# A change to a kernel

A Trainium2 kernel in raw Bass for eight cores. Each change is traced through the code before it is run; then its result is given, and at the end why.

## The inputs

From the reference program:

~~~python
D_MODEL = 1024
BATCH = 8
SEQ = 4096
DEPTH = 1
DA_HEADS = 4
DA_HEAD_DIM = 64
DA_V_DIM = 2 * DA_HEAD_DIM
DA_WIDTH = DA_HEADS * DA_V_DIM
QK_WIDTH = DA_HEADS * 2 * DA_HEAD_DIM
FT_GROUPS = 4
FT_GROUP_DIM = 128
FT_WIDTH = FT_GROUPS * FT_GROUP_DIM
MIX_WIDTH = DA_WIDTH + FT_WIDTH
IN_PROJ_WIDTH = 2 * QK_WIDTH + DA_WIDTH + FT_WIDTH
D_FF = 2816
CONV_WIDTH = 3
Q_BLOCK = 128
EPS = 1e-6
SUBLN_EPS = 1e-5
def setup_inputs(seed: int = 0) -> dict:
    key = jax.random.key(seed)
    ks = jax.random.split(key, 16)
    f32 = jnp.float32
    nrm = lambda k, shape, s: (jax.random.normal(k, shape, f32) * s)
    return {
        "x": jax.random.normal(ks[0], (BATCH, SEQ, D_MODEL), f32),
        "g_mix": 1.0 + nrm(ks[1], (DEPTH, D_MODEL), 0.02),
        "w_in": nrm(ks[2], (DEPTH, D_MODEL, IN_PROJ_WIDTH), D_MODEL ** -0.5),
        "lambda_q1": nrm(ks[3], (DEPTH, DA_HEAD_DIM), 0.1),
        "lambda_k1": nrm(ks[4], (DEPTH, DA_HEAD_DIM), 0.1),
        "lambda_q2": nrm(ks[5], (DEPTH, DA_HEAD_DIM), 0.1),
        "lambda_k2": nrm(ks[6], (DEPTH, DA_HEAD_DIM), 0.1),
        "g_subln": 1.0 + nrm(ks[7], (DEPTH, DA_V_DIM), 0.02),
        "w_ft": nrm(ks[8], (DEPTH, FT_GROUPS, FT_GROUP_DIM, FT_GROUP_DIM), FT_GROUP_DIM ** -0.5),
        "w_out": nrm(ks[9], (DEPTH, MIX_WIDTH, D_MODEL), MIX_WIDTH ** -0.5),
        "g_ffn": 1.0 + nrm(ks[10], (DEPTH, D_MODEL), 0.02),
        "w_up": nrm(ks[11], (DEPTH, D_MODEL, 2 * D_FF), D_MODEL ** -0.5),
        "w_conv": nrm(ks[12], (DEPTH, CONV_WIDTH, 2 * D_FF), CONV_WIDTH ** -0.5),
        "b_conv": nrm(ks[13], (DEPTH, 2 * D_FF), 0.01),
        "w_down": nrm(ks[14], (DEPTH, D_FF, D_MODEL), D_FF ** -0.5),
        "g_final": 1.0 + nrm(ks[15], (D_MODEL,), 0.02),
    }
~~~

## The kernel

This version passes the check below. Parts that the changes do not touch are left out, as marked.

~~~python
import math
from contextlib import ExitStack
import numpy as np
import concourse.bass as bass
import concourse.mybir as mybir
from concourse.bass_utils import run_bass_kernel_spmd
F32 = mybir.dt.float32
BF16 = mybir.dt.bfloat16
F16 = mybir.dt.float16
I32 = mybir.dt.int32
AF = mybir.ActivationFunctionType
ALU = mybir.AluOpType
AX = mybir.AxisListType
S_LEN = 4096
D = 1024
NT = S_LEN // 128
KC = D // 128
NH = 4
DFF = 2816
# ... lines 20 to 24 left out
PI_IN = 3.1415925
FT_NORM = 1.0 / math.sqrt(4096.0 * 128.0)
def build_program():
    nc = bass.Bass("TRN2", target_bir_lowering=False, dynamic_dma_scratch_size=8192)
    def dr(n, shp, dt=F32, kind="ExternalInput"):
        return nc.dram_tensor(n, shp, dt, kind=kind).ap()
    x_d = dr("x", [S_LEN, D])
    gmix_d = dr("g_mix", [D])
    win_d = dr("w_in", [D, 2048])
    lq1_d, lk1_d, lq2_d, lk2_d = (dr(n, [64]) for n in ("lambda_q1", "lambda_k1", "lambda_q2", "lambda_k2"))
    gsub_d = dr("g_subln", [128])
    wft_d = dr("w_ft", [4, 128, 128])
    wout_d = dr("w_out", [D, D])
    gffn_d = dr("g_ffn", [D])
    wup_d = dr("w_up", [D, 2 * DFF])
    wconv_d = dr("w_conv", [3, 2 * DFF])
    bconv_d = dr("b_conv", [2 * DFF])
    wdn_d = dr("w_down", [DFF, D])
    gfin_d = dr("g_final", [D])
    y_d = dr("y", [S_LEN, D], F32, "ExternalOutput")
# ... lines 45 to 50 stand in the diff
    def at(name, shape, dt, off):
        return nc.alloc_sbuf_tensor_at(name, shape, dt, offset=SB0 + off)
    with ExitStack() as st:
        def sem(name):
            return st.enter_context(nc.semaphore(name))
        mixT = at("mixT", [128, 8, S_LEN], BF16, MIX_O)
        ident = at("ident", [128, 128], BF16, CON_O)
        gsub = at("gsub", [128, 128], F32, CON_O + 256)
        wcv = at("wcv", [128, 4, 2 * NCH], F32, CON_O + 768)
        lams = at("lams", [128, 8], F32, CON_O + 1472)
        nbias = at("nbias", [128, 1], F32, CON_O + 1504)
# ... lines 62 to 68 left out
        T2 = at("T2", [128, 64], BF16, CON_O + 1856)
        R2 = at("R2", [128, 4], I32, CON_O + 1984)
        win_sb = mixT[:, 0:4, :].rearrange("p a (b n) -> p (a b) n", n=2048)
        QT = at("QT", [128, NH, S_LEN], BF16, QT_O)
        KT = at("KT", [128, NH, S_LEN], BF16, KT_O)
# ... lines 74 to 79 left out
        X_O, H_O, E_O = R_O + 40384, R_O + 56768, R_O + 77248
# ... lines 81 to 83 left out
        hT = [at("hT%d" % i, [128, KC, 512], BF16, H_O + 8192 * i) for i in range(2)]
        xn = [at("xn%d" % i, [128, D], BF16, E_O + 2048 * i) for i in range(2)]
        Di = at("Di", [128, 2, 256], I32, E_O + 4096)
        lamt = at("lamt", [128, 4, 64], F32, E_O + 6144)
        row_i = at("row_i", [128, 64], I32, E_O + 7168)
        row = at("row", [128, 64], F32, E_O + 7424)
        kp_i = at("kp_i", [128, 128], I32, E_O + 7680)
        kp = at("kp", [128, 128], F32, E_O + 8192)
        offt = at("offt", [128, 128], F32, E_O + 8704)
        iota_i = at("iota_i", [128, 128], I32, E_O + 9216)
        Rcol = at("Rcol", [128, 60], I32, E_O + 9728)
        part_i = at("part_i", [128, 1], I32, E_O + 9984)
        pcol = at("pcol", [128, 1], F32, E_O + 10016)
        ricol = at("ricol", [128, 1], F32, E_O + 10048)
        p64_i = at("p64_i", [128, 1], I32, E_O + 10080)
        p64 = at("p64", [128, 1], F32, E_O + 10112)
        offc = at("offc", [128, 3], F32, E_O + 10144)
        wfs = [at("wfs%d" % i, [128, 2, 128], F32, QT_O + 8192 * i + 7168) for i in range(2)]
        WC = at("WC", [128, 256], F32, QT_O + 2 * 8192 + 7168)
# ... lines 103 to 108 stand in the diff
        Zb = [at("Zb0", [128, 512], BF16, X_O + 13952), at("Zb1", [128, 512], BF16, E_O + 8192)]
        Yb = [at("Yb0", [128, 512], BF16, X_O + 14976), at("Yb1", [128, 512], BF16, E_O + 7168)]
        Eb = at("Eb", [128, 3, 2, 512], BF16, E_O)
        on_t = at("on_t", [128, 4, 128], BF16, E_O + 6144)
        Y2 = [at("Y2_%d" % i, [128, 8, 512], BF16, KT_O + 8192 * i) for i in range(3)]
        NX1 = 7
        Wout = at("Wout", [128, KC, D], BF16, QT_O)
        wup = [at("wup%d" % i, [128, 2, KC, 128], BF16, QT_O + 16384 + 4096 * i) for i in range(3)]
        xn2 = [at("xn2_%d" % i, [128, D], BF16, QT_O + 28672 + 2048 * i) for i in range(2)]
        x1 = at("x1", [128, NX1, D], F32, KT_O)
        gffn = at("gffn", [128, D], F32, KT_O + 28672)
# ... lines 120 to 125 left out
        pa = st.enter_context(nc.psum_tensor("pa", [128, 1024], F32))
        pb = st.enter_context(nc.psum_tensor("pb", [128, 1024], F32))
        pc = st.enter_context(nc.psum_tensor("pc", [128, 1536], F32))
        N_CONST = 5 * 16
        SC128 = 2.0 * PI_IN / 128.0
        SC64 = 2.0 * PI_IN / 64.0
        SC4096 = 2.0 * PI_IN / 4096.0
        s_wupc, s_wdnc, s_woutc, s_wcv = sem("w_upcast"), sem("w_dncast"), sem("w_outcast"), sem("w_conv")
# ... lines 134 to 139 stand in the diff
        s_y2 = [sem("d_y2_%d" % i) for i in range(3)]
        def evicted(n):
            sp, oi = divmod(n, 12)
            if on_scalar(oi):
                return s_evA, 4 * sp + oi // 2 + 1
            return s_evD, 8 * sp + (oi // 2 + 1 if oi < 8 else oi - 8 + 5)
        def on_scalar(oi):
# ... lines 147 to 165 stand in the diff
            s_gm = sem("a_gm")
            s_ident = sem("a_ident")
            s_sq, s_var, s_ln, s_rstd = sem("a_sq"), sem("a_var"), sem("a_ln"), sem("a_rstd")
            s_tr, s_hT, s_v = sem("a_tr"), sem("a_hT"), sem("a_v")
            def a_sync(e):
                def load_x(t):
                    if t >= NX:
                        e.wait_ge(s_xnA, t - NX + 1)
# ... lines 174 to 179 stand in the diff
                for i, ld in enumerate((lq1_d, lk1_d, lq2_d, lk2_d)):
                    e.dma_start(out=lamt[:, i, :], in_=ld.partition_broadcast(128)).then_inc(s_const, 16)
                for i in range(2):
# ... lines 183 to 210 stand in the diff
                for n in range(2):
                    e.wait_ge(*evicted(12 * n))
                    for c in range(2):
# ... lines 214 to 219 stand in the diff
            def a_tensor(e):
                e.wait_ge(s_ident, 1)
                for sp in range(NSP + 1):
                    for tt in range(4):
                        t = sp * 4 + tt
                        if sp < NSP:
                            e.wait_ge(s_xnA, t + 1)
                            if t >= 1:
                                e.wait_ge(s_hT, t)
                            for kc in range(KC):
                                ins = e.transpose(pt[:, kc * 128:(kc + 1) * 128], xn[t % 2][:, kc * 128:(kc + 1) * 128], ident[:])
                            ins.then_inc(s_tr, 1)
                        if sp > 0:
                            hs = (sp - 1) % 2
                            for oi in range(tt * 3, tt * 3 + 3):
                                n = (sp - 1) * 12 + oi
                                bank = n % 3
                                col0 = (0, 512, 1536)[oi // 4] + oi % 4 * 128
                                if oi == 0:
                                    e.wait_ge(s_hT, 4 * sp)
                                if sp == 1 and oi % 4 == 0:
                                    e.wait_ge(s_win[(0, 1, 3)[oi // 4]], 16)
                                if n >= 3:
                                    e.wait_ge(*evicted(n - 3))
                                for kc in range(KC):
                                    ins = e.matmul(pc[:, bank * 512:(bank + 1) * 512], lhsT=win_sb[:, kc, col0:col0 + 128], rhs=hT[hs][:, kc, :], start=(kc == 0), stop=(kc == KC - 1))
                                ins.then_inc(s_proj, 1)
                        if t == 28:
                            e.wait_ge(s_sin, 2)
                            e.wait_ge(s_wfs, 32)
                            for g in range(4):
                                pg = pa if g < 2 else pb
                                for ri in range(2):
                                    c0 = 512 + g % 2 * 256 + ri * 128
                                    ins = e.matmul(pg[:, c0:c0 + 128], lhsT=WC[:, ri * 128:(ri + 1) * 128], rhs=wfs[g // 2][:, g % 2, :], start=True, stop=True)
                            ins.then_inc(s_gm2, 1)
# ... lines 256 to 262 stand in the diff
                            for kc in range(KC):
                                ins = e.matmul(pv[:, 0:512], lhsT=hT[sp % 2][:, kc, tt * 128:(tt + 1) * 128], rhs=win_sb[:, kc, 1024:1536], start=(kc == 0), stop=(kc == KC - 1))
                            ins.then_inc(s_v, 1)
            def a_scalar(e):
                def statistics(t):
                    c = t % 4
                    e.wait_ge(s_x[t % NX], 16 * (t // NX + 1))
                    if t >= 4:
                        e.wait_ge(s_xnA, t - 3)
# ... lines 272 to 276 left out
                    e.wait_ge(s_ln, t + 1)
                    e.activation(out=ssq[:, c:c + 1], in_=ssq[:, c:c + 1], func=AF.Exp, scale=-0.5).then_inc(s_rstd, 1)
                statistics(0)
                for sp in range(NSP + 1):
                    for tt in range(4):
                        t = sp * 4 + tt
                        if t + 1 < NT:
                            statistics(t + 1)
# ... lines 285 to 295 stand in the diff
                                for q in range(2):
                                    e.activation(out=fpm[:, h, q, :], in_=R2f[:], func=AF.Exp, scale=SLOPES[h] * (1 if q == 0 else -1))
                        if sp < NSP:
                            e.wait_ge(s_tr, t + 1)
# ... lines 300 to 305 stand in the diff
                                if on_scalar(oi):
                                    e.wait_ge(s_proj, n + 1)
# ... lines 308 to 314 stand in the diff
                    e.wait_ge(s_sq, t + 1)
                    e.tensor_scalar(out=ssq[:, c:c + 1], in0=ssq[:, c:c + 1], scalar1=1.0 / D, scalar2=EPS, op0=ALU.mult, op1=ALU.add).then_inc(s_var, 1)
                    e.wait_ge(s_rstd, t + 1)
                    if t >= 2:
                        e.wait_ge(s_tr, t - 1)
                    e.scalar_tensor_tensor(out=xn[t % 2][:], in0=xt[t % NX][:], scalar=ssq[:, c:c + 1], in1=gmix[:], op0=ALU.mult, op1=ALU.mult).then_inc(s_xnA, 1)
                def constants(part):
                    if part == 0:
                        e.wait_ge(s_iotaB, 1)
                        e.tensor_copy(out=R2f[:], in_=R2[:]).then_inc(s_pre, 1)
                        e.tensor_copy(out=ident16[:], in_=ident[:])
                    elif 1 <= part <= NH:
                        h = part - 1
                        e.tensor_scalar(out=colb[:, h, 0:30], in0=Rcol[:, 0:30], scalar1=SLOPES[h], scalar2=None, op0=ALU.mult)
                        e.tensor_scalar(out=colb[:, h, 30:60], in0=Rcol[:, 30:60], scalar1=-SLOPES[h], scalar2=None, op0=ALU.mult)
                    elif 5 <= part <= 4 + NH:
                        h = part - 5
                        e.tensor_scalar(out=Bt[:, h, :, :], in0=Di[:], scalar1=0.0, scalar2=-16.0 * SLOPES[h], op0=ALU.max, op1=ALU.mult)
                    elif part == 10:
                        e.wait_ge(s_const, N_CONST)
                        e.tensor_scalar(out=gsub[:], in0=gsub[:], scalar1=1.0 - LAMBDA_INIT, scalar2=None, op0=ALU.mult)
                        e.tensor_tensor(out=lamt[:, 0, :], in0=lamt[:, 0, :], in1=lamt[:, 1, :], op=ALU.mult).then_inc(s_lam, 1)
                        e.tensor_tensor(out=lamt[:, 2, :], in0=lamt[:, 2, :], in1=lamt[:, 3, :], op=ALU.mult).then_inc(s_lam, 1)
                    elif part == 11:
# ... lines 339 to 372 stand in the diff
                            e.tensor_scalar(out=G[:, 2 * i:2 * i + 2, :].rearrange("p g n -> p (g n)"), in0=pg[:, 512:1024], scalar1=FT_NORM, scalar2=None, op0=ALU.mult).then_inc(s_G, 1)
# ... lines 374 to 407 stand in the diff
            s_num, s_nrm, s_ot, s_ss, s_var, s_ln, s_rstd, s_on = (sem("b_" + n) for n in ("num", "nrm", "ot", "ss", "var", "ln", "rstd", "on"))
            ptf = pt[:].bitcast(F32)
            blocks = [(h, r) for h in range(NH) for r in range(8)]
            steps = [(n, h, r, kt) for n, (h, r) in enumerate(blocks) for kt in range(NT)]
            F0 = 24
            def group_of(n, r, kt):
                return 2 * n + (1 if kt >= 4 * r + 2 else 0)
            def closes(r, kt):
# ... lines 416 to 439 left out
            def acc_ap(idx):
                o0 = (idx // 3) * 512 + (idx % 3) * 129
                return pc[:, o0:o0 + 129]
            def oul(t, idx):
                return Oul[:, t, idx // 3, (idx % 3) * 129:(idx % 3) * 129 + 129]
            def oul_rows(i0):
                return Oul[:, 0, :, :].rearrange("p b v -> p (b v)")[:, i0 * 129:(i0 + 4) * 129].rearrange("p (j v) -> p j v", j=4)[:, :, 0:128]
            def out_cols(m):
# ... lines 448 to 453 stand in the diff
                    e.wait_ge(s_pte, use_no[("y", b)] + 1)
                    e.dma_start(out=y_s[b, :, :], in_=Yb[b % 2][:]).then_inc(s_yst[b % 2], 16)
                for i in range(2):
                    e.wait_ge(s_yst[i], 16 * 32)
                src = y_s.rearrange("b (r k) c -> r b k c", r=2)
                for q in range(8):
                    if q < 3:
                        e.wait_ge(s_qk, 8 * NT * (q + 1))
# ... lines 462 to 480 left out
            def b_tensor(e):
# ... lines 482 to 506 left out
                                e.wait_ge(s_oev, 3 * (g - 1) + idx // 3 + 1)
                            ins = e.matmul(acc_ap(idx), lhsT=Eb[:, si % 3, c, j * 128:(j + 1) * 128], rhs=VA[:, kt, h, :], start=(opens and idx % 3 == 0), stop=(closes(r, kt) and idx in (2, 5, 7)))
                            if closes(r, kt) and idx in (2, 5):
                                ins.then_inc(s_avb, 1)
                    ins.then_inc(s_av, 1)
                def unit(kind, i):
                    e.wait_ge(s_pte, use_no[(kind, i)])
                    if kind == "z":
                        for g in range(4):
# ... lines 516 to 521 stand in the diff
                        e.wait_ge(s_y2[q % 3], 32 * (q // 3 + 1))
                        for k in range(8):
                            ins = e.matmul(ptf[:, k * 64:(k + 1) * 64], lhsT=Y2[q % 3][:, k, g * 128:(g + 1) * 128], rhs=T2[:], start=(k == 0), stop=(k == 7))
                    ins.then_inc(s_ptf, 1)
                e.wait_ge(s_evA, 4 * NSP)
                e.wait_ge(s_evD, 8 * NSP)
                e.wait_ge(s_vev, NT)
                e.wait_ge(s_qz, 2)
# ... lines 530 to 536 stand in the diff
                    if unit_at(n, r, kt):
                        unit(*unit_at(n, r, kt))
                    av(si)
                    if kt == TURN and n >= 1:
                        turn(e, n - 1)
            def b_scalar(e):
                def rstd(m):
                    e.wait_ge(s_var, m + 1)
# ... lines 545 to 553 stand in the diff
                    e.wait_ge(s_qk, si + 1)
                    if si >= 3:
                        e.wait_ge(s_av, si - 2)
                    e.activation(out=Eb[:, si % 3, :, :].rearrange("p c n -> p (c n)"), in_=ps[:, 0:1024], func=AF.Exp, bias=colb[:, h, a + 28:a + 29], scale=0.125).then_inc(s_exp, 1)
                    if kt == 22 and n >= 1:
                        rstd(n - 1)
                rstd(len(blocks) - 1)
            def combine_part(e, m, part):
                h, r = blocks[m]
                if part == 0:
                    e.wait_ge(s_oev, 6 * (m + 1))
                    for idx in range(8):
                        e.tensor_scalar(out=oul(0, idx), in0=oul(0, idx), scalar1=fpm[:, h, 0, idx % 4:idx % 4 + 1], scalar2=None, op0=ALU.mult).then_inc(s_num, 1)
                elif part == 1:
                    for idx in range(8):
                        e.wait_ge(s_num, 16 * m + idx + 1)
                        e.scalar_tensor_tensor(out=oul(0, idx), in0=oul(1 + m % 2, idx), scalar=fpm[:, h, 1, idx % 4:idx % 4 + 1], in1=oul(0, idx), op0=ALU.mult, op1=ALU.add).then_inc(s_num, 1)
                elif part == 2:
# ... lines 572 to 574 left out
                    for idx in range(8):
                        e.tensor_scalar(out=oul(0, idx)[:, 0:128], in0=oul(0, idx)[:, 0:128], scalar1=rden[:, idx:idx + 1], scalar2=None, op0=ALU.mult).then_inc(s_nrm, 1)
                else:
                    e.wait_ge(s_nrm, 9 * (m + 1))
                    e.scalar_tensor_tensor(out=oul_rows(0), in0=oul_rows(4), scalar=lams[:, 4:5], in1=oul_rows(0), op0=ALU.mult, op1=ALU.add).then_inc(s_ot, 1)
                    e.wait_ge(s_ot, m + 1)
                    for j in range(4):
                        o_j = oul(0, j)[:, 0:128]
                        e.scalar_tensor_tensor(out=oul(0, 4 + j)[:, 0:128], in0=o_j, scalar=1.0, in1=o_j, op0=ALU.mult, op1=ALU.mult, accum_out=ssb[:, j:j + 1]).then_inc(s_ss, 1)
                    e.wait_ge(s_ss, 4 * (m + 1))
                    e.tensor_scalar(out=ssb[:], in0=ssb[:], scalar1=1.0 / 128, scalar2=SUBLN_EPS, op0=ALU.mult, op1=ALU.add).then_inc(s_var, 1)
            def combine(e, m):
                for part in range(4):
                    combine_part(e, m, part)
            def scaled_rows(e, m):
# ... lines 590 to 592 left out
                for j in range(4):
                    e.scalar_tensor_tensor(out=on_t[:, j, :], in0=oul(0, j)[:, 0:128], scalar=ssb[:, j:j + 1], in1=gsub[:], op0=ALU.mult, op1=ALU.mult).then_inc(s_on, 1)
# ... lines 595 to 597 left out
                e.tensor_copy(out=mixT[:, h, r * 512:(r + 1) * 512], in_=pt[:, 0:512]).then_inc(s_pte, 1)
            def b_vector(e):
                def unit_out(kind, i):
                    e.wait_ge(s_ptf, use_no[(kind, i)] + 1)
                    if kind == "z":
                        e.tensor_copy(out=Zb[i % 2][:], in_=ptf).then_inc(s_pte, 1)
                    elif kind == "y":
                        if i >= 2:
                            e.wait_ge(s_yst[i % 2], 16 * (i // 2))
# ... lines 607 to 613 stand in the diff
                        g = group_of(n, r, kt)
                        if kt == NT - 1:
                            t = 0
                            if n >= 1:
                                e.wait_ge(s_on, 4 * n)
                        else:
                            t = 1 + n % 2
                            if n >= 2:
                                e.wait_ge(s_num, 16 * (n - 1))
# ... lines 623 to 631 left out
                    if n >= 1:
                        for part, place in enumerate(combine_places(r)):
                            if kt == place:
                                combine_part(e, n - 1, part)
# ... lines 636 to 640 left out
        def mlp(steps, blocks, uses, use_no, turn_last, combine, scaled_rows, rows_out):
            NB = 8
            HU = 2 * NCH
            s_x = [sem("f_xin%d" % i) for i in range(NX1)]
            s_y = [sem("f_y%d" % i) for i in range(NX1)]
            s_wup = [sem("f_wup%d" % i) for i in range(3)]
            s_outp, s_x1, s_sq, s_var, s_ln, s_rstd, s_xn = (sem("f_" + n) for n in ("outp", "x1", "sq", "var", "ln", "rstd", "xn"))
            s_tr, s_h2T, s_edge = sem("f_tr"), sem("f_h2T"), sem("f_edge")
            s_up, s_ctr, s_cnv, s_silu, s_aT = sem("f_up"), sem("f_ctr"), sem("f_cnv"), sem("f_silu"), sem("f_aT")
            s_down, s_res, s_sqE, s_varE, s_lnE, s_rstdE, s_yn = (sem("f_" + n) for n in ("down", "res", "sqE", "varE", "lnE", "rstdE", "yn"))
# ... lines 651 to 656 left out
            def f_sync(e):
                def load_wup(n):
                    if n >= 3:
                        e.wait_ge(s_up, 2 * (n - 2))
                    e.dma_start(out=wup[n % 3][:].rearrange("p a k c -> p (a k c)"), in_=wup_s[n % NCH, :, :]).then_inc(s_wup[n % 3], 16)
# ... lines 662 to 673 left out
                e.wait_ge(s_wupc, 16 * 2 * KC)
# ... lines 675 to 701 left out
            def f_pool(e):
# ... lines 703 to 706 left out
                for u in range(NB * NCH):
# ... lines 708 to 712 left out
                    e.tensor_tensor(out=aT[:, i, :], in0=tgv[u % 3][:, 0, :, :].rearrange("p h n -> p (h n)"), in1=tgv[u % 3][:, 1, :, :].rearrange("p h n -> p (h n)"), op=ALU.mult).then_inc(s_aT, 1)
            def f_tensor(e):
                def out_proj(T):
# ... lines 716 to 718 left out
                    for half in range(2):
                        for kc in range(KC):
                            ins = e.matmul(pp[:, half * 512:(half + 1) * 512], lhsT=mixT[:, kc, T * 128:(T + 1) * 128], rhs=Wout[:, kc, half * 512:(half + 1) * 512], start=(kc == 0), stop=(kc == KC - 1))
                    ins.then_inc(s_outp, 1)
                def turn(T):
# ... lines 724 to 728 left out
                    for kc in range(KC):
                        ins = e.transpose(pt[:, kc * 128:(kc + 1) * 128], xn2[T % 2][:, kc * 128:(kc + 1) * 128], ident[:])
                    ins.then_inc(s_tr, 1)
                def up(b, i, gv):
# ... lines 733 to 738 left out
                    for half in range(2):
                        if i == 0 and gv == 0:
                            e.wait_ge(s_h2T, 4 * b + 3 if half == 0 else min(4 * b + 5, NT))
                        lo, hi = b * 512 + half * 256 - 1, b * 512 + half * 256 + 257
# ... lines 743 to 746 left out
                        for kc in range(KC):
                            ins = e.matmul(pp[:, half, o:o + hi - lo], lhsT=wup[ck % 3][:, gv, kc, :], rhs=mixT[:, kc, lo:hi], start=(kc == 0), stop=(kc == KC - 1))
                    ins.then_inc(s_up, 1)
                def down(g):
# ... lines 751 to 753 left out
                    for half in range(2):
                        for i in range(NCH):
                            if j == 0 and half == 0:
                                e.wait_ge(s_aT, b * NCH + i + 1)
                            ins = e.matmul(pc[:, half * 512:(half + 1) * 512], lhsT=aT[:, i, j * 128:(j + 1) * 128], rhs=Wdn[:, i, half * 512:(half + 1) * 512], start=(i == 0), stop=(i == NCH - 1))
# ... lines 759 to 793 left out
            def f_scalar(e):
                def square(T):
# ... lines 796 to 803 left out
                    e.activation(out=ssF[:, c:c + 1], in_=ssF[:, c:c + 1], func=AF.Exp, scale=-0.5).then_inc(s_rstd, 1)
                def transposed(T):
                    e.wait_ge(s_tr, T + 1)
                    e.activation(out=mixT[:, :, T * 128:(T + 1) * 128], in_=pt[:].rearrange("p (k m) -> p k m", k=KC), func=AF.Copy).then_inc(s_h2T, 1)
                def final_rstd(g):
# ... lines 809 to 816 left out
                    e.activation(out=ssE[:, j:j + 1], in_=ssE[:, j:j + 1], func=AF.Exp, scale=-0.5).then_inc(s_rstdE, 1)
# ... lines 818 to 826 left out
                for b in range(NB):
                    for i in range(NCH):
# ... lines 829 to 831 left out
                        for gv in range(2):
                            ch = i + gv * NCH
                            e.wait_ge(s_up, 2 * u + gv + 1)
                            e.activation(out=tgv[u % 3][:, gv, :, :], in_=banks(2 * i + gv)[:, :, 1:257], func=AF.Identity, scale=wcv[:, 1, ch:ch + 1], bias=wcv[:, 3, ch:ch + 1]).then_inc(s_ctr, 1)
# ... lines 836 to 847 left out
            def f_vector(e):
                def residual(T):
# ... lines 850 to 853 left out
                    e.tensor_tensor(out=xs, in0=xs, in1=pp[:], op=ALU.add).then_inc(s_x1, 1)
                def normed(T):
# ... lines 856 to 858 left out
                    e.tensor_scalar(out=ssF[:, c:c + 1], in0=ssF[:, c:c + 1], scalar1=1.0 / D, scalar2=EPS, op0=ALU.mult, op1=ALU.add).then_inc(s_var, 1)
                    e.wait_ge(s_rstd, T + 1)
                    e.scalar_tensor_tensor(out=xn2[T % 2][:], in0=xs, scalar=ssF[:, c:c + 1], in1=gffn[:], op0=ALU.mult, op1=ALU.mult).then_inc(s_xn, 1)
# ... lines 862 to 877 left out
                for b in range(NB):
                    e.wait_ge(s_edge, 3 if b < NB - 1 else 6)
                    for i in range(NCH):
                        u = b * NCH + i
                        for gv in range(2):
                            n = 2 * u + gv
                            ch = i + gv * NCH
                            dst = tgv[u % 3][:, gv, :, :]
                            src = banks(2 * i + gv)
                            e.wait_ge(s_ctr, n + 1)
                            e.scalar_tensor_tensor(out=dst, in0=src[:, :, 0:256], scalar=wcv[:, 0, ch:ch + 1], in1=dst, op0=ALU.mult, op1=ALU.add).then_inc(s_cnv, 1)
                            e.wait_ge(s_cnv, 2 * n + 1)
                            e.scalar_tensor_tensor(out=dst, in0=src[:, :, 2:258], scalar=wcv[:, 2, ch:ch + 1], in1=dst, op0=ALU.mult, op1=ALU.add).then_inc(s_cnv, 1)
# ... lines 891 to 894 left out
                    for j in range(4):
# ... lines 896 to 898 left out
                        e.tensor_tensor(out=xs, in0=xs, in1=pc[:, 0:1024], op=ALU.add).then_inc(s_res, 1)
# ... lines 900 to 905 left out
                        e.tensor_scalar(out=ssE[:, j:j + 1], in0=ssE[:, j:j + 1], scalar1=1.0 / D, scalar2=EPS, op0=ALU.mult, op1=ALU.add).then_inc(s_varE, 1)
# ... lines 907 to 909 left out
                        e.scalar_tensor_tensor(out=xs, in0=xs, scalar=ssE[:, j:j + 1], in1=gfin[:], op0=ALU.mult, op1=ALU.mult).then_inc(s_yn, 1)
# ... lines 911 to 960 left out
~~~

## The check

Each version is built for the chip and then run in the instruction-level simulator with its race detector on. The run must end, and the outputs must be finite and agree with the reference within bounds. A version can fail by a data race, a semaphore race, a deadlock, NaN or inf, wrong values, a read of memory that it has not written, or a refusal by the build. The simulator fills memory that was never written with NaN and refuses most reads of bytes that still belong to an earlier tile.

## Change 1, to the kernel above

~~~diff
--- before.py
+++ after.py
@@ -45,6 +45,7 @@
     wup_s = nc.dram_tensor("wup_s", [NCH, 128, 2 * KC * 128], BF16).ap()
     wdn_s = nc.dram_tensor("wdn_s", [DFF, D], BF16).ap()
     wout_s = nc.dram_tensor("wout_s", [D, D], BF16).ap()
+    mb_s = nc.dram_tensor("mb_s", [128, 32 * 128], BF16).ap()
     y_s = nc.dram_tensor("y_s", [64, 128, 512], BF16).ap()
     SB0 = (nc.sbuf_base + 31) // 32 * 32
     MIX_O, CON_O, QT_O, KT_O, R_O = 0, 65536, 67584, 100352, 133120
@@ -103,6 +104,9 @@
         ci2 = at("ci2", [128, 2, 128], I32, QT_O + 3 * 8192 + 7168)
         ci = at("ci", [128, 128], I32, KT_O + 7168)
         t2_i = at("t2_i", [128, 64], I32, KT_O + 7680)
+        vst = at("vst", [128, KC, 512], F32, KT_O + 16384)
+        MBq = at("MBq", [128, 32, 128], BF16, KT_O + 8192)
+        PHq = [at("PHq%d" % i, [128, 8, 128], I32, H_O + 8192 + 4096 * i) for i in range(2)]
         PH = [at("PH%d" % i, [128, 8, 128], I32, X_O + 4096 * i) for i in range(4)]
         MB = at("MB", [128, 64, 128], BF16, H_O)
         Oul = at("Oul", [128, 3, 3, 387], F32, X_O)
@@ -134,6 +138,7 @@
         s_wd, s_wo, s_gffn, s_gfin = sem("w_dn"), sem("w_out"), sem("w_gffn"), sem("w_gfin")
         s_proj, s_evA, s_evD, s_vev, s_xnA = sem("a_proj"), sem("a_evA"), sem("a_evD"), sem("a_vev"), sem("a_xn")
         s_phs, s_ph, s_MB, s_G = sem("d_phs"), sem("d_ph"), sem("d_MB"), sem("d_G")
+        s_mbst, s_mbld = sem("d_mbst"), sem("d_mbld")
         s_qz, s_qp, s_qk, s_exp = sem("b_qz"), sem("b_qp"), sem("b_qk"), sem("b_exp")
         s_ptf, s_pte = sem("b_ptf"), sem("b_pte")
         s_yst = [sem("d_yst%d" % i) for i in range(2)]
@@ -147,19 +152,24 @@
             return oi < 8 and oi % 2 == 0
         NSP = NT // 4
         s_iota0, s_iotaB, s_iotaF, s_const, s_lam, s_lame = sem("a_iota"), sem("a_iotaB"), sem("a_iotaF"), sem("a_const"), sem("a_lam"), sem("a_lame")
+        s_val, s_vcA, s_vcD = sem("a_val"), sem("a_vcA"), sem("a_vcD")
         s_pre, s_prep, s_sin, s_wfs, s_gm2 = sem("a_pre"), sem("a_prep"), sem("a_sin"), sem("a_wfs"), sem("a_gm2")
-        def phases(e, c):
-            if c == 0:
+        def phase_buf(q):
+            return PHq[q % 2] if q < 4 else PH[q - 4]
+        def phases(e, q):
+            if q == 4:
                 e.wait_ge(s_xnA, NT)
-            if c >= 4:
-                e.wait_ge(s_MB, c - 3)
+            elif q in (2, 3):
+                e.wait_ge(s_MB, q - 1)
+            b0 = 8 * ((q + 4) % 8)
             for i in range(8):
-                e.scalar_tensor_tensor(out=PH[c % 4][:, i, :], in0=kp[:], scalar=row[:, 8 * c + i:8 * c + i + 1], in1=offt[:], op0=ALU.mult, op1=ALU.add).then_inc(s_phs, 1)
-            e.wait_ge(s_phs, 8 * (c + 1))
-            e.tensor_single_scalar(out=PH[c % 4][:], in_=PH[c % 4][:], scalar=4095, op=ALU.bitwise_and).then_inc(s_ph, 1)
-        def sines(e, c):
-            e.wait_ge(s_ph, c + 1)
-            e.activation(out=MB[:, 8 * c:8 * c + 8, :], in_=PH[c % 4][:], func=AF.Sin, scale=SC4096, bias=nbias[:, 0:1]).then_inc(s_MB, 1)
+                e.scalar_tensor_tensor(out=phase_buf(q)[:, i, :], in0=kp[:], scalar=row[:, b0 + i:b0 + i + 1], in1=offt[:], op0=ALU.mult, op1=ALU.add).then_inc(s_phs, 1)
+            e.wait_ge(s_phs, 8 * (q + 1))
+            e.tensor_single_scalar(out=phase_buf(q)[:], in_=phase_buf(q)[:], scalar=4095, op=ALU.bitwise_and).then_inc(s_ph, 1)
+        def sines(e, q):
+            e.wait_ge(s_ph, q + 1)
+            dst = MBq if q < 4 else MB
+            e.activation(out=dst[:, 8 * (q % 4):8 * (q % 4) + 8, :], in_=phase_buf(q)[:], func=AF.Sin, scale=SC4096, bias=nbias[:, 0:1]).then_inc(s_MB, 1)
         def projection():
             s_x = [sem("a_x%d" % i) for i in range(NX)]
             s_win = [sem("a_win%d" % i) for i in range(4)]
@@ -174,6 +184,8 @@
                     e.dma_start(out=xt[t % NX][:], in_=x_d[t * 128:(t + 1) * 128, :]).then_inc(s_x[t % NX], 16)
                 load_x(0)
                 e.dma_start(out=gmix[:], in_=gmix_d.partition_broadcast(128)).then_inc(s_gm, 16)
+                for i in range(4):
+                    e.dma_start(out=vst[:, 2 * i:2 * i + 2, :], in_=win_d[256 * i:256 * i + 256, 1024:1536].rearrange("(k p) n -> p k n", p=128)).then_inc(s_val, 16)
                 load_x(1)
                 load_x(2)
                 e.dma_start(out=gsub[:], in_=gsub_d.partition_broadcast(128)).then_inc(s_const, 16)
@@ -183,28 +195,26 @@
                     e.dma_start(out=wfs[i][:], in_=wft_d[2 * i:2 * i + 2, :, :].rearrange("g c d -> c g d")).then_inc(s_wfs, 16)
                 for t in range(3, NT):
                     load_x(t)
+                    if t == 4:
+                        e.wait_ge(s_MB, 4)
+                        e.dma_start(out=mb_s[:, :], in_=MBq[:].rearrange("p b n -> p (b n)")).then_inc(s_mbst, 16)
             def a_pool(e):
                 e.iota(iota_i[:], pattern=[[1, 128]], base=0, channel_multiplier=-1).then_inc(s_iota0, 1)
-                wsrc = win_d.rearrange("(k p) n -> p k n", p=128)
-                for q, c0 in ((2, 1024), (0, 0), (1, 512), (3, 1536)):
-                    e.dma_start(out=win_sb[:, :, c0:c0 + 512], in_=wsrc[:, :, c0:c0 + 512]).then_inc(s_win[q], 16)
+                e.iota(ci[:], pattern=[[1, 128]], base=0, channel_multiplier=0)
+                e.iota(part_i[:], pattern=[[0, 1]], base=0, channel_multiplier=1)
+                e.iota(row_i[:], pattern=[[1, 64]], base=0, channel_multiplier=64)
+                e.iota(kp_i[:], pattern=[[0, 2], [1, 64]], base=0, channel_multiplier=0)
+                e.iota(t2_i[:], pattern=[[1, 64]], base=0, channel_multiplier=0).then_inc(s_iotaF, 1)
                 e.memset(VA[:, :, :, 128:129], 1.0)
                 e.iota(Rcol[:], pattern=[[128, 60]], base=-28 * 128 - 256, channel_multiplier=1)
                 e.iota(R2[:], pattern=[[128, 4]], base=-256, channel_multiplier=1)
                 e.iota(Di[:, 0, :], pattern=[[-1, 256]], base=128, channel_multiplier=1)
                 e.iota(Di[:, 1, :], pattern=[[1, 256]], base=0, channel_multiplier=-1).then_inc(s_iotaB, 1)
-                e.iota(ci[:], pattern=[[1, 128]], base=0, channel_multiplier=0)
-                e.iota(part_i[:], pattern=[[0, 1]], base=0, channel_multiplier=1)
-                e.iota(row_i[:], pattern=[[1, 64]], base=0, channel_multiplier=64)
-                e.iota(kp_i[:], pattern=[[0, 2], [1, 64]], base=0, channel_multiplier=0)
-                e.iota(t2_i[:], pattern=[[1, 64]], base=0, channel_multiplier=0).then_inc(s_iotaF, 1)
-                usrc = wup_d.rearrange("(k p) (a i c) -> k a p i c", p=128, a=2, c=128)
-                udst = wup_s.rearrange("i p (a k c) -> k a p i c", a=2, k=KC)
-                e.wait_ge(s_xnA, 4)
-                for kc in range(KC):
-                    for a in range(2):
-                        e.dma_start(out=udst[kc, a], in_=usrc[kc, a]).then_inc(s_wupc, 16)
-                e.wait_ge(s_iotaF, 1)
+                e.wait_ge(s_val, 64)
+                wsrc = win_d.rearrange("(k p) n -> p k n", p=128)
+                for q, c0 in ((0, 0), (1, 512), (3, 1536)):
+                    e.dma_start(out=win_sb[:, :, c0:c0 + 512], in_=wsrc[:, :, c0:c0 + 512]).then_inc(s_win[q], 16)
+                e.wait_ge(s_iotaB, 1)
                 for i in range(2):
                     e.memset(Qp[64:128, i, 0, :], 0.0)
                     e.memset(Qp[0:64, i, 1, :], 0.0).then_inc(s_qz, 1)
@@ -214,6 +224,11 @@
                         rows = slice(c * 64, c * 64 + 64)
                         e.tensor_copy(out=Qp[rows, n, c, :], in_=QT[rows, 0, n * 512:(n + 1) * 512]).then_inc(s_qp, 1)
                 e.wait_ge(s_xnA, NT)
+                usrc = wup_d.rearrange("(k p) (a i c) -> k a p i c", p=128, a=2, c=128)
+                udst = wup_s.rearrange("i p (a k c) -> k a p i c", a=2, k=KC)
+                for kc in range(KC):
+                    for a in range(2):
+                        e.dma_start(out=udst[kc, a], in_=usrc[kc, a]).then_inc(s_wupc, 16)
                 e.dma_start(out=wout_s[:, :], in_=wout_d[:, :]).then_inc(s_woutc, 16)
                 for c in range(2):
                     e.dma_start(out=wdn_s[c * (DFF // 2):(c + 1) * (DFF // 2), :], in_=wdn_d[c * (DFF // 2):(c + 1) * (DFF // 2), :]).then_inc(s_wdnc, 16)
@@ -256,7 +271,8 @@
                         if sp < NSP:
                             pv = pa if t % 2 == 0 else pb
                             if t == 0:
-                                e.wait_ge(s_win[2], 16)
+                                e.wait_ge(s_vcD, 2)
+                                e.wait_ge(s_vcA, 2)
                             e.wait_ge(s_hT, t + 1)
                             if t >= 2:
                                 e.wait_ge(s_vev, t - 1)
@@ -285,11 +301,6 @@
                         if t == 20:
                             e.wait_ge(s_lam, 4)
                             e.activation(out=lams[:, 2:4], in_=lams[:, 0:2], func=AF.Exp).then_inc(s_lame, 1)
-                        if t == 26:
-                            e.wait_ge(s_prep, 18)
-                            for half in range(2):
-                                e.activation(out=WC[:, half * 128:(half + 1) * 128], in_=ci2[:, half, :], func=AF.Sin, scale=SC128, bias=nbias[:, 0:1]).then_inc(s_sin, 1)
-                            e.activation(out=T2[:], in_=t2_i[:], func=AF.Sin, scale=SC64, bias=nbias[:, 0:1]).then_inc(s_sin, 1)
                         if t == 21:
                             e.wait_ge(s_pre, 1)
                             for h in range(NH):
@@ -300,6 +311,16 @@
                             if tt == 0 and sp >= 2:
                                 e.wait_ge(s_proj, 12 * (sp - 1))
                             e.activation(out=hT[sp % 2][:, :, tt * 128:(tt + 1) * 128], in_=pt[:].rearrange("p (k n) -> p k n", k=KC), func=AF.Copy).then_inc(s_hT, 1)
+                        if t == 0:
+                            for i in (2, 3):
+                                e.wait_ge(s_val, 64)
+                                e.activation(out=win_sb[:, 2 * i:2 * i + 2, 1024:1536], in_=vst[:, 2 * i:2 * i + 2, :], func=AF.Copy).then_inc(s_vcA, 1)
+                            e.wait_ge(s_prep, 18)
+                            for half in range(2):
+                                e.activation(out=WC[:, half * 128:(half + 1) * 128], in_=ci2[:, half, :], func=AF.Sin, scale=SC128, bias=nbias[:, 0:1]).then_inc(s_sin, 1)
+                            e.activation(out=T2[:], in_=t2_i[:], func=AF.Sin, scale=SC64, bias=nbias[:, 0:1]).then_inc(s_sin, 1)
+                            for q in range(4):
+                                sines(e, q)
                         if sp > 0:
                             for oi in range(tt * 3, tt * 3 + 3):
                                 n = (sp - 1) * 12 + oi
@@ -308,7 +329,7 @@
                                     dst = (QT, KT)[oi // 4]
                                     e.activation(out=dst[:, oi % 4, (sp - 1) * 512:sp * 512], in_=pc[:, n % 3 * 512:(n % 3 + 1) * 512], func=AF.Copy).then_inc(s_evA, 1)
                                     if sp == NSP:
-                                        sines(e, oi // 2)
+                                        sines(e, 4 + oi // 2)
             def a_vector(e):
                 def scaled(t):
                     c = t % 4
@@ -339,34 +360,6 @@
                         e.wait_ge(s_lam, 2)
                         e.reduce_sum(out=lams[:, 0:1], in_=lamt[:, 0, :], axis=AX.X).then_inc(s_lam, 1)
                         e.reduce_sum(out=lams[:, 1:2], in_=lamt[:, 2, :], axis=AX.X).then_inc(s_lam, 1)
-                    elif part == 12:
-                        e.wait_ge(s_iotaF, 1)
-                        e.tensor_copy(out=pcol[:], in_=part_i[:]).then_inc(s_prep, 1)
-                        e.tensor_copy(out=kp[:], in_=kp_i[:]).then_inc(s_prep, 1)
-                        e.tensor_single_scalar(out=p64_i[:], in_=part_i[:], scalar=63, op=ALU.bitwise_and).then_inc(s_prep, 1)
-                        e.tensor_single_scalar(out=row_i[:], in_=row_i[:], scalar=4095, op=ALU.bitwise_and).then_inc(s_prep, 1)
-                    elif part == 13:
-                        e.wait_ge(s_prep, 4)
-                        e.tensor_scalar(out=ci[:], in0=ci[:], scalar1=pcol[:, 0:1], scalar2=None, op0=ALU.mult).then_inc(s_prep, 1)
-                        e.tensor_scalar(out=ricol[:], in0=pcol[:], scalar1=64.0, scalar2=None, op0=ALU.is_ge).then_inc(s_prep, 1)
-                        e.tensor_copy(out=row[:], in_=row_i[:]).then_inc(s_prep, 1)
-                        e.tensor_copy(out=p64[:], in_=p64_i[:]).then_inc(s_prep, 1)
-                    elif part == 14:
-                        e.wait_ge(s_prep, 8)
-                        e.tensor_single_scalar(out=ci2[:, 0, :], in_=ci[:], scalar=96, op=ALU.add).then_inc(s_prep, 1)
-                        e.tensor_single_scalar(out=ci2[:, 1, :], in_=ci[:], scalar=127, op=ALU.bitwise_and).then_inc(s_prep, 1)
-                        e.tensor_scalar(out=offc[:, 0:1], in0=ricol[:], scalar1=-1024.0, scalar2=3072.0, op0=ALU.mult, op1=ALU.add).then_inc(s_prep, 1)
-                        e.tensor_scalar(out=offc[:, 1:2], in0=ricol[:], scalar1=3072.0, scalar2=None, op0=ALU.mult).then_inc(s_prep, 1)
-                        e.tensor_scalar(out=offc[:, 2:3], in0=ricol[:], scalar1=-16.0, scalar2=48.0, op0=ALU.mult, op1=ALU.add).then_inc(s_prep, 1)
-                    elif part == 15:
-                        e.wait_ge(s_prep, 13)
-                        e.tensor_single_scalar(out=ci2[:, 0, :], in_=ci2[:, 0, :], scalar=127, op=ALU.bitwise_and).then_inc(s_prep, 1)
-                        e.tensor_scalar(out=offt[:, 0:64], in0=kp[:, 0:64], scalar1=0.0, scalar2=offc[:, 0:1], op0=ALU.mult, op1=ALU.add).then_inc(s_prep, 1)
-                        e.tensor_scalar(out=offt[:, 64:128], in0=kp[:, 64:128], scalar1=0.0, scalar2=offc[:, 1:2], op0=ALU.mult, op1=ALU.add).then_inc(s_prep, 1)
-                        e.tensor_scalar(out=t2_i[:], in0=t2_i[:], scalar1=p64[:, 0:1], scalar2=offc[:, 2:3], op0=ALU.mult, op1=ALU.add).then_inc(s_prep, 1)
-                    elif part == 17:
-                        e.wait_ge(s_prep, 17)
-                        e.tensor_single_scalar(out=t2_i[:], in_=t2_i[:], scalar=63, op=ALU.bitwise_and).then_inc(s_prep, 1)
                     elif part == 22:
                         e.wait_ge(s_gm2, 1)
                         for i, pg in enumerate((pa, pb)):
@@ -374,34 +367,69 @@
                     elif part == 16:
                         e.wait_ge(s_lame, 1)
                         e.scalar_tensor_tensor(out=lams[:, 4:5], in0=lams[:, 3:4], scalar=-LAMBDA_INIT, in1=lams[:, 2:3], op0=ALU.add, op1=ALU.subtract)
+                def table_start():
+                    e.wait_ge(s_iotaF, 1)
+                    e.tensor_copy(out=pcol[:], in_=part_i[:]).then_inc(s_prep, 1)
+                    e.tensor_copy(out=kp[:], in_=kp_i[:]).then_inc(s_prep, 1)
+                    e.tensor_single_scalar(out=p64_i[:], in_=part_i[:], scalar=63, op=ALU.bitwise_and).then_inc(s_prep, 1)
+                    e.tensor_single_scalar(out=row_i[:], in_=row_i[:], scalar=4095, op=ALU.bitwise_and).then_inc(s_prep, 1)
+                    e.wait_ge(s_prep, 4)
+                    e.tensor_scalar(out=ci[:], in0=ci[:], scalar1=pcol[:, 0:1], scalar2=None, op0=ALU.mult).then_inc(s_prep, 1)
+                    e.tensor_scalar(out=ricol[:], in0=pcol[:], scalar1=64.0, scalar2=None, op0=ALU.is_ge).then_inc(s_prep, 1)
+                    e.tensor_copy(out=row[:], in_=row_i[:]).then_inc(s_prep, 1)
+                    e.tensor_copy(out=p64[:], in_=p64_i[:]).then_inc(s_prep, 1)
+                    e.wait_ge(s_prep, 8)
+                    e.tensor_single_scalar(out=ci2[:, 0, :], in_=ci[:], scalar=96, op=ALU.add).then_inc(s_prep, 1)
+                    e.tensor_single_scalar(out=ci2[:, 1, :], in_=ci[:], scalar=127, op=ALU.bitwise_and).then_inc(s_prep, 1)
+                    e.tensor_scalar(out=offc[:, 0:1], in0=ricol[:], scalar1=-1024.0, scalar2=3072.0, op0=ALU.mult, op1=ALU.add).then_inc(s_prep, 1)
+                    e.tensor_scalar(out=offc[:, 1:2], in0=ricol[:], scalar1=3072.0, scalar2=None, op0=ALU.mult).then_inc(s_prep, 1)
+                    e.tensor_scalar(out=offc[:, 2:3], in0=ricol[:], scalar1=-16.0, scalar2=48.0, op0=ALU.mult, op1=ALU.add).then_inc(s_prep, 1)
+                    e.wait_ge(s_prep, 13)
+                    e.tensor_single_scalar(out=ci2[:, 0, :], in_=ci2[:, 0, :], scalar=127, op=ALU.bitwise_and).then_inc(s_prep, 1)
+                    e.tensor_scalar(out=offt[:, 0:64], in0=kp[:, 0:64], scalar1=0.0, scalar2=offc[:, 0:1], op0=ALU.mult, op1=ALU.add).then_inc(s_prep, 1)
+                    e.tensor_scalar(out=offt[:, 64:128], in0=kp[:, 64:128], scalar1=0.0, scalar2=offc[:, 1:2], op0=ALU.mult, op1=ALU.add).then_inc(s_prep, 1)
+                    e.tensor_scalar(out=t2_i[:], in0=t2_i[:], scalar1=p64[:, 0:1], scalar2=offc[:, 2:3], op0=ALU.mult, op1=ALU.add).then_inc(s_prep, 1)
+                    e.wait_ge(s_prep, 17)
+                    e.tensor_single_scalar(out=t2_i[:], in_=t2_i[:], scalar=63, op=ALU.bitwise_and).then_inc(s_prep, 1)
                 e.memset(nbias[:], -PI_IN)
                 e.wait_ge(s_iota0, 1)
                 e.tensor_single_scalar(out=ident[:], in_=iota_i[:], scalar=0, op=ALU.is_equal).then_inc(s_ident, 1)
+                table_start()
+                phases(e, 0)
                 e.wait_ge(s_gm, 16)
                 scaled(0)
+                phases(e, 1)
                 for sp in range(NSP + 1):
                     for tt in range(4):
                         t = sp * 4 + tt
                         if t + 1 < NT:
                             scaled(t + 1)
+                        if t == 0:
+                            for i in (0, 1):
+                                e.wait_ge(s_val, 64)
+                                e.tensor_copy(out=win_sb[:, 2 * i:2 * i + 2, 1024:1536], in_=vst[:, 2 * i:2 * i + 2, :]).then_inc(s_vcD, 1)
+                            phases(e, 2)
+                            phases(e, 3)
                         constants(4 * sp + tt - 8)
                         if sp > 0:
                             for oi in range(tt * 3, tt * 3 + 3):
                                 n = (sp - 1) * 12 + oi
+                                if n == 5:
+                                    e.wait_ge(s_mbst, 16)
                                 if not on_scalar(oi):
                                     e.wait_ge(s_proj, n + 1)
                                     src = pc[:, n % 3 * 512:(n % 3 + 1) * 512]
                                     cols = slice((sp - 1) * 512, sp * 512)
                                     dst = QT[:, oi % 4, cols] if oi < 4 else KT[:, oi % 4, cols] if oi < 8 else mixT[:, 4 + oi % 4, cols]
                                     e.tensor_copy(out=dst, in_=src).then_inc(s_evD, 1)
-                                if sp == NSP and oi % 2 == 1:
-                                    phases(e, (oi + 1) // 2)
+                                if sp == NSP and oi in (1, 3, 5):
+                                    phases(e, 4 + (oi + 1) // 2)
                         if sp < NSP:
                             e.wait_ge(s_v, t + 1)
                             pv = pa if t % 2 == 0 else pb
                             e.tensor_copy(out=VA[:, t, :, 0:128], in_=pv[:, 0:512].rearrange("p (h v) -> p h v", h=NH)).then_inc(s_vev, 1)
                         if t == NT - 1:
-                            phases(e, 0)
+                            phases(e, 4)
             return a_sync, a_pool, a_tensor, a_scalar, a_vector
         def attention():
             s_av, s_avb, s_oev = sem("b_av"), sem("b_avb"), sem("b_oev")
@@ -448,6 +476,9 @@
                 q, g = divmod(m, 4)
                 return mixT[:, 4 + g, :].rearrange("p (kb kq) -> p kb kq", kq=64)[:, :, q * 8:(q + 1) * 8]
             def b_sync(e):
+                e.wait_ge(s_proj, 12 * NSP)
+                e.wait_ge(s_mbst, 16)
+                e.dma_start(out=MB[:, 32:64, :].rearrange("p b n -> p (b n)"), in_=mb_s[:, :]).then_inc(s_mbld, 16)
                 e.dma_start(out=wcv[:, 0:3, :], in_=wconv_d.rearrange("t (c p) -> p t c", p=128), allow_slow_non_contiguous=True).then_inc(s_wcv, 16)
                 e.dma_start(out=wcv[:, 3, :], in_=bconv_d.rearrange("(c p) -> p c", p=128), allow_slow_non_contiguous=True).then_inc(s_wcv, 16)
                 for b in range(64):
@@ -516,6 +547,10 @@
                             for ri in range(2):
                                 ins = e.matmul(ptf[ri * 64:(ri + 1) * 64, g * 128:(g + 1) * 128], lhsT=mixT[:, 4 + g, i:S_LEN:64], rhs=G[:, g, ri * 128:(ri + 1) * 128], start=(g == 0), stop=(g == 3))
                     elif kind == "y":
+                        if i == 0:
+                            e.wait_ge(s_MB, 8)
+                        if i == 32:
+                            e.wait_ge(s_mbld, 16)
                         ins = e.matmul(ptf, lhsT=MB[:, i, :], rhs=Zb[i % 2][:], start=True, stop=True)
                     else:
                         q, g = divmod(i, 4)
@@ -530,7 +565,6 @@
                 e.wait_ge(s_G, 2)
                 qk(0)
                 qk(1)
-                e.wait_ge(s_MB, 8)
                 for si, (n, h, r, kt) in enumerate(steps):
                     if si + 2 < len(steps):
                         qk(si + 2)
@@ -545,9 +579,6 @@
                     e.activation(out=ssb[:], in_=ssb[:], func=AF.Ln).then_inc(s_ln, 1)
                     e.wait_ge(s_ln, m + 1)
                     e.activation(out=ssb[:], in_=ssb[:], func=AF.Exp, scale=-0.5).then_inc(s_rstd, 1)
-                e.wait_ge(s_proj, 12 * NSP)
-                for c in range(4, 8):
-                    sines(e, c)
                 for si, (n, h, r, kt) in enumerate(steps):
                     a = kt - 4 * r
                     ps = pa if si % 2 == 0 else pb
@@ -607,7 +638,6 @@
                         e.tensor_copy(out=Yb[i % 2][:], in_=ptf).then_inc(s_pte, 1)
                     else:
                         e.tensor_copy(out=out_cols(i), in_=ptf.rearrange("p (k n) -> p n k", k=8)).then_inc(s_pte, 1)
-                phases(e, 7)
                 e.wait_ge(s_MB, 8)
                 for si, (n, h, r, kt) in enumerate(steps):
                     if closes(r, kt):
~~~

### Trace

1. Hunks in order.
 - DRAM `mb_s` [128, 4096] BF16 is added.
 - SBUF `vst` (16384 B at KT_O+16384), `MBq` (8192 B at KT_O+8192) and `PHq` (2 × 4096 B at H_O+8192) are added.
 - Semaphores `s_mbst`, `s_mbld`, `s_val`, `s_vcA`, `s_vcD` are added.
 - `phases`/`sines` are reindexed: q 0..3 give blocks 32..63 into `MBq`, and q 4..7 give blocks 0..31 into `MB`.
 - Sync gains four V-weight loads and the `mb_s` store.
 - Pool reorders its iotas, drops the V load, waits `s_val`, and moves the w_up casts later.
 - Tensor waits on the casts at t=0, and its `s_MB` wait moves into the y units.
 - Scalar moves the WC/T2 sines and four table sines to t=0, and the rest to the last evictions.
 - Vector moves the table preparation to the front. `b_sync` loads `MB[:, 32:64]`. `b_scalar` and `b_vector` lose their sines and phases.

2. Table indices. `b0 = 8 * ((q + 4) % 8)` gives 32, 40, 48, 56 for q=0..3 and 0, 8, 16, 24 for q=4..7. The destination index `8 * (q % 4)` is 0, 8, 16, 24 in `MBq`, then the same in `MB`. The store copies all 32 blocks, and the load puts them at `MB[:, 32:64, :]`. Block b of MB is therefore the same table row set as before.

3. Table preparation. The increments of `s_prep` in `table_start` are 4, 4, 5, 4, 1 = 18, with waits at 4, 8, 13, 17 between them. The Trainium skill's VectorE page warns that a read after a write on that engine needs a semaphore. `phases(e, 0)` reads `kp` (within the first 4), `row` (within 8) and `offt` (within 17), all behind the 17 wait. The inputs come from Pool: `s_iotaF` rides on the last of five iotas, which cover `ci`, `part_i`, `row_i`, `kp_i` and `t2_i`. The 18th operation, on `t2_i`, is read by Scalar after `e.wait_ge(s_prep, 18)`. `nbias` is set before all of these on Vector.

4. Does the start deadlock?
 - Vector runs ident, `table_start`, `phases(0)`, `scaled(0)`, `phases(1)`, `scaled(1)`, two casts, then `phases(2)`, which waits `s_MB` ≥ 1.
 - Scalar runs `statistics(0)`, `statistics(1)`, waits `s_tr` ≥ 1, copies hT, does two casts, the 18 wait, the WC/T2 sines, then `sines(0)`.
 - `s_tr` needs only `s_ident` ≥ 1 and `s_xnA` ≥ 1 on Tensor, before Tensor reaches its `s_vcD` wait.
 - `statistics(1)` needs `s_var` from `scaled(1)`, and `scaled(1)` needs `s_sq` and `s_rstd` from `statistics(1)`. Neither stands behind `phases(2)`.
 - `sines(0)` and `sines(1)` need `s_ph` 1 and 2, issued before that point. They release `phases(2)` and `phases(3)`, whose `s_ph` 3 and 4 release the last two sines.
 The chain runs forward.

5. Sync. `load_x(3)` and `load_x(4)` wait for small counts of `s_xnA`. NX is in a left-out line. Loads 0, 1 and 2 are issued before any such loop, and `scaled(0)` and `scaled(1)` need only those. The store then waits `s_MB` ≥ 4, which Scalar reaches in its t=0 body without x tile 5. Vector's wait on `s_mbst` stands at n=5 (sp=1, tt=1). No cycle follows.

6. PHq aliases hT1 (H_O+8192..16384). `PHq[0]` is rewritten at q=2 after `s_MB` ≥ 1 and `PHq[1]` at q=3 after `s_MB` ≥ 2, so the reads are over. hT1 is first written by Scalar at t=4; before that, Scalar's `s_ln` wait in `statistics(2)`, on an activation issued after `sines(3)`, covers its own reads, and `sines(3)` itself waited `s_ph` ≥ 4. Vector's last write there is behind that wait.

7. MBq aliases KT head 1 (KT_O+8192..16384). Is KT head 1 written before the store has read MBq? Its first writer is oi=5, n=5. `on_scalar(5)` is false, so Vector writes it, after `e.wait_ge(s_mbst, 16)`. Head 0, written by Scalar at n=4, starts at KT_O and never enters those bytes. The store itself reads after four sines, counted on completion. That wait is placed exactly at the first writer.

8. vst aliases KT heads 2 and 3. Vector reads vst k 0..3, which is head 2, and Scalar writes head 2 at n=6. Scalar reads k 4..7, which is head 3, and Vector writes head 3 at n=7. These cross engines with no direct wait. Tensor, however, takes `s_vcD` ≥ 2 and `s_vcA` ≥ 2 at t=0, before any projection, and both evictions wait `s_proj` ≥ 7 and ≥ 8. Both reads are therefore complete before either write.

9. V weights. Row range 256i..256i+255 splits into k=2i, 2i+1, matching `vst[:, 2 * i:2 * i + 2, :]`. The load is F32 to F32, legal for Sync, where the Trainium skill's DMA page reserves casting for GpSimd. Four loads share `s_val`, but every wait is for 64, the whole total, so partial counts cannot satisfy one. The four casts cover k 0..7 at columns 1024..1535. Tensor's waits on `s_win` indices 0, 1, 3 match the three Pool loads that remain.

10. Scratch in QT and KT. WC is now written at t=0 in QT head 2 from byte 7168, and read by Tensor at t=28. That QT slice is columns 3584 and up, written only at sp=8. ci2 sits in the same slice of head 3. `ci` and `t2_i` are at KT_O+7168 and 7680, touched by KT head 0 only at sp=8. All earlier QT and KT columns end below byte 7168 of their head.

11. Last evictions. `phases(4)` runs at t=31, then 5, 6, 7 after oi = 1, 3, 5. `sines(4..7)` follow oi = 0, 2, 4, 6. Scalar at oi=2 waits for oi=1's phase, at oi=4 for oi=3's and at oi=6 for oi=5's. Tensor can supply each, since n waits for `evicted(n - 3)`, always an earlier eviction, and n=84 also for `s_hT` ≥ 32, which Scalar reaches at t=31. PH lies over xt, and q=4 waits `s_xnA` ≥ 32. Scalar's reads of xt precede through `s_sq`, which `scaled` waits on. q=5..7 follow on Vector, each with its own buffer.

12. MB over hT. Sines 4..7 write MB blocks 0..31, which is H_O..H_O+8192 = hT0. At sp=8, `hs = 7 % 2 = 1`, so Tensor reads hT1. hT0's last readers are projections up to n=83, done once `s_proj` ≥ 85 lets Scalar past oi=0. The load into blocks 32..63 (hT1) waits `e.wait_ge(s_proj, 12 * NSP)`, that is 96, after every projection and every V matmul of sp=7, since MATMULs complete in order. It also waits `s_mbst` ≥ 16, so the DRAM contents have landed.

13. Removed waits in attention. Tensor no longer waits `s_MB` ≥ 8 up front. What did it cover? MB is read only in the y unit. Unit i=0 waits 8 and i=32 waits `s_mbld` ≥ 16, which suffices if y units come in rising order; that schedule is left out. Vector keeps `e.wait_ge(s_MB, 8)` before writing Oul, Zb0 and Yb0 over PH. Scalar's Eb covers xn and Di, and their readers finished before `s_qk`, through `s_evD` and Tensor's order. Zb1 and Yb1 cover row, kp and offt; Vector's last reads of these, in phase 7, are covered by the same `s_MB` ≥ 8 wait.

14. Pool. The `s_xnA` ≥ 4 wait before the Qp memsets is gone. Qp's address is in a left-out line, so no overlap can be shown. `e.wait_ge(s_iotaB, 1)` still precedes them. The w_up casts move behind `s_xnA` ≥ 32 and are still collected by `e.wait_ge(s_wupc, 16 * 2 * KC)` = 256, from 8 × 2 DMAs.

15. Weighing. No printed line leaves an unordered access, a cycle or a wrong block. What stays unseen is Qp's place, NX and the y schedule. The riskiest new access is Vector's KT head 1 write over MBq, closed by the `s_mbst` wait at n=5. Next is the `mb_s` load over hT1, closed by `s_proj` ≥ 96. The forecast is that the version passes.

Verdict before the run: it passes the check (chance of passing: 88 in 100).

### Result

The version passed the check. It also gave the right result on a Trainium2 chip.

## Why change 1 passed

A near version failed with a data race:

~~~text
RaceCondition: Serialization hazard (Pool instruction with Q7 core 4 writing SBUF partitions 64-79 then Pool instruction with Q7 core 0 writing SBUF partitions 64-79): the earlier instruction is Pool instruction #15 and engine Pool is only synchronized with Pool instructions through #10 when the current instruction issues; two Q7 cores both reading, or both writing, the same 16 SBUF partitions at the same time can corrupt data and hang the Pool engine (seen on trn2 hardware). Make the Pool engine wait for the earlier instruction's completion before it issues the current one.
Earlier instruction:
[cut]
~~~

From that version to this one:

~~~diff
--- before.py
+++ after.py
@@ -215,5 +215,5 @@
                 for q, c0 in ((0, 0), (1, 512), (3, 1536)):
                     e.dma_start(out=win_sb[:, :, c0:c0 + 512], in_=wsrc[:, :, c0:c0 + 512]).then_inc(s_win[q], 16)
-                e.wait_ge(s_iotaF, 1)
+                e.wait_ge(s_iotaB, 1)
                 for i in range(2):
                     e.memset(Qp[64:128, i, 0, :], 0.0)
~~~

The place where it could most easily have broken is the reordered Pool prologue. The change moves the iota that increments `s_iotaF` ahead of the memset of `VA` and the iotas of `Rcol`, `R2`, `Di[:, 0, :]` and `Di[:, 1, :]`. These five write from partition 0, so core 4 writes partitions 64-79. `e.memset(Qp[64:128, i, 0, :], 0.0)` starts at partition 64, so its core 0 writes 64-79. `e.wait_ge(s_iotaB, 1)` orders them, because `Di[:, 1, :]`, the last of the five, carries `s_iotaB`.

The near version waited on `s_iotaF` there. Its message says Pool was synchronized only through #10 while #15 was outstanding. That gap of five matches the five instructions, so #10 is likely the `t2_i` iota, #15 the `Di[:, 1, :]` iota and the later one the first Qp memset; the part of the message shown names no tensor. Before the change `s_iotaF` was incremented by the last Pool iota, so the same wait covered them all.

The rule, from the message: two Q7 cores must not write the same 16 partitions at once, and Pool must wait for the earlier completion. The GPSIMD page likewise says that consecutive Pool instructions are no barrier between cores.

The trace in hindsight. Steps 6 to 8 and 12 close the buffer reuse; the Pool hazard is closed by the wait that step 14 quotes, but the trace does not connect the two. Step 14 says "`e.wait_ge(s_iotaB, 1)` still precedes them": the wait does precede them, but "still" is false, since the diff puts it there in place of `e.wait_ge(s_iotaF, 1)`. The step never asks which Q7 core writes which partitions, the risk the near version shows. Steps 5, 11, 13 and 14 rest partly on left-out lines (NX, the xt and Qp addresses, the y schedule). The pass, also on a chip, settles those doubts for this version.

To carry over. When Pool instructions are reordered, check that a wait or an explicit drain before a Pool instruction starting at another partition covers the last earlier Pool instruction in which a different core also reads, or also writes, the same 16 partitions.
